# A change to a kernel

A Trainium2 kernel in Tile. Each change is traced through the code before it is run; then its result is given, and at the end why.

## The inputs

From the reference program:

~~~python
D_MODEL = 1024
BATCH = 1
SEQ = 256
DEPTH = 2
CHUNK = 64
N_META = 16
N_A_LAYERS = DEPTH // 2
N_B_LAYERS = DEPTH - N_A_LAYERS
D_RNN = 3 * D_MODEL // 2
N_LRU_BLOCKS = 16
LRU_BLOCK = D_RNN // N_LRU_BLOCKS
LRU_C = 8.0
CONV_A_WIDTH = 4
N_FOX_HEADS = 16
FOX_HEAD_DIM = D_MODEL // N_FOX_HEADS
Q_BLOCK = 128
D_FF = ((8 * D_MODEL // 3 + 255) // 256) * 256
CONV_F_WIDTH = 3
DN_ALPHA = (2 * DEPTH) ** 0.25
DN_BETA = (8 * DEPTH) ** -0.25
LN_EPS = 1e-5
D_FF_2 = 2752
HEAD_DIM = 64
HEAD_SLOTS = 16
NUM_BUCKETS = 32
T5_MAX_EXACT = 16
T5_MAX_DIST = 128
GATHER_Q_BLOCK = 32
RMS_EPS = 1e-6
NEG_INF = -1e30
MLA_HEADS = 8
MLA_NOPE = 64
MLA_ROPE = 32
MLA_V = 64
MLA_Q_LORA = 256
MLA_KV_LORA = 128
ROPE_THETA = 10000.0
NSA_HEADS = 8
NSA_GROUPS = 2
NSA_HPG = NSA_HEADS // NSA_GROUPS
NSA_CMP_LEN = 32
NSA_CMP_STRIDE = 16
NSA_CMP_HID = 256
NSA_SLC_BLOCK = 64
NSA_SLC_TOP = 8
NSA_WINDOW = 512
NSA_FORCED = 1e6
DIL_PAIRS = ((128, 1), (512, 4), (2048, 16))
DIL_HPG = 4
def setup_inputs(seed=0):
    out = dict(first_inputs(seed))
    for name, value in second_inputs(seed + 1).items():
        if name != "x":
            out[name + "_2"] = value
    return out
def setup_inputs(seed=0):
    import zlib
    import numpy as np
    out = dict(_drawn_inputs(seed))
    spreads = {}
    factors = {'a_conv_b': 2.803,
     'a_b_r': 8.0,
     'a_b_i': 8.0,
     'kv_f_b': 3.04,
     'f_conv_b': 6.01,
     'mla_q_norm_g_2': 8.0,
     'mla_kv_norm_g_2': 4.787,
     'mla_qk_g_2': 8.0,
     'nsa_cmp_pe_2': 3.775,
     'nsa_qk_g_2': 8.0,
     'dil_qk_g_2': 8.0,
     'moba_qk_g_2': 8.0}
    for name, (base, spread) in spreads.items():
        noise = np.random.default_rng([zlib.crc32(name.encode()), seed]).standard_normal(out[name].shape)
        drawn = base * np.exp(spread * noise) if base else spread * noise
        out[name] = jnp.asarray(drawn.astype(out[name].dtype))
    for name, factor in factors.items():
        out[name] = (out[name] * factor).astype(out[name].dtype)
    return out
~~~

## The kernel

This version passes the check below. Parts that the changes do not touch are left out, as marked.

~~~python
import math
import concourse.bass as bass
import concourse.tile as tile
from concourse import mybir
F32 = mybir.dt.float32
F32R = mybir.dt.float32r
AF = mybir.ActivationFunctionType
OP = mybir.AluOpType
AX = mybir.AxisListType
PSUM = bass.MemoryType.PSUM
DRAM = bass.MemoryType.DRAM
D = 1024
KC = 8
S = 256
NM = 16
L = S + NM
# ... lines 17 to 21 left out
class Kernel:
    def __init__(self, tc, a, out, dbg=None):
        self.tc, self.nc, self.a, self.out, self.dbg = tc, tc.nc, a, out, dbg
    def tile(self, shape, tag, dt=F32, bufs=None):
        self.n = getattr(self, "n", 0) + 1
        kw = {} if bufs is None else {"bufs": bufs}
        return self.sb.tile(list(shape), dt, tag=tag, name=f"{tag}_{self.n}", **kw)
    def psum(self, tag="s"):
        self.n = getattr(self, "n", 0) + 1
        return self.pp.tile([128, 512], F32, tag=tag, name=f"p{tag}_{self.n}")
# ... lines 32 to 42 left out
        mm(ps, wh, xh, start=start, stop=False)
        mm(ps, wh, xl, start=False, stop=False)
        mm(ps, wl, xh, start=False, stop=stop)
    def raw(self, src, k, w):
        parts = []
        step = min(k, 2048 // w)
        for k0 in range(0, k, step):
# ... lines 50 to 58 left out
            parts.append((k0, kn, t))
        return parts
    def wsplit(self, parts, k, c0, w=128):
# ... lines 62 to 66 left out
    def gemm_in(self, *args, **kw):
        for _ in self.gemm_steps(*args, **kw):
            pass
    def gemm_steps(self, W, cols, xh, xl, n0, n1, epilogue, first=False, tag="g"):
        kmax = W.shape[0] // 128
        for c0, w in cols:
            for m in range(w // 128):
                if m % 2 == 0:
                    b = min(256, w - m * 128)
                    parts = self.raw(W[:, c0 + m * 128 : c0 + m * 128 + b], kmax, b)
                hi, lo = self.wsplit(parts, kmax, (m % 2) * 128)
                if first and m < 4:
                    epilogue(c0 // 128 + m, self.first_tile(hi, lo))
                    yield
# ... lines 81 to 84 left out
                epilogue(c0 // 128 + m, ps)
                yield
    def first_tile(self, hi, lo):
        nc = self.nc
        xh, xl, T, mean, r = self.first
        ps = self.psum("g")[:, : T + 2]
        for k in range(KC):
            self.mm3(ps, hi[:, k, :], lo[:, k, :], xh[:, k, :], xl[:, k, :], k == 0, k == KC - 1)
# ... lines 93 to 99 left out
    def gemm_out(self, W, K, xs, epilogue, load=None, mid=None, before=None):
        nk = -(-K // 128)
        groups = [(k0, min(2, nk - k0)) for k0 in range(0, nk, 2)]
        for half in range(2):
            pss = [self.psum("g") for _ in range(4)]
            rawt = {}
            for k0, kn in groups:
                if k0 % 4 == 0:
# ... lines 108 to 113 left out
                    elif nfull:
                        self.nc.sync.dma_start(
                            t[:, :nfull, :],
                            W[r0 : r0 + nfull * 128, cs].rearrange("(k p) c -> p k c", p=128),
                        )
                    if r0 + nfull * 128 < r1:
                        self.nc.sync.dma_start(t[: r1 - r0 - nfull * 128, nfull, :], W[r0 + nfull * 128 : r1, cs])
# ... lines 121 to 134 left out
                if not last and k0:
                    self.ada(int(K > 2000 and (half, k0) in self.plan["out"]))
# ... lines 137 to 139 left out
                for m in range(4):
# ... lines 141 to 148 left out
                    if last:
                        epilogue(half * 4 + m, pss[m][:, : xh.shape[-1]])
# ... lines 151 to 153 left out
    def stage(self, st, pieces, eng=None):
# ... lines 155 to 165 left out
    def new_x(self, tags=("xh", "xl")):
        self.xh, self.xl = (self.tile([128, KC, L], t, F32R) for t in tags)
    def out_norm(self, W, K, xs, hp, T, gcol, bcol, x0, last=False, early=None, late=None, before=None):
# ... lines 169 to 172 left out
        st = {}
        fh = fl = None
        def open_ahead():
            nonlocal fh, fl
            fh, fl = (self.tile([128, KC, T + 2], t, F32R) for t in early)
# ... lines 178 to 194 left out
        def epi(m, ps):
# ... lines 196 to 226 left out
        self.gemm_out(W, K, xs, epi, mid=mid, before=before)
# ... lines 228 to 240 left out
        for c in range(KC):
            nc.gpsimd.tensor_sub(hp[:, c, :], hp[:, c, :], mb)
        r = self.rsqrt(v, self.eps_ln, 1e-5, T, "m1")
        if early:
            self.first = fh, fl, T, mb, r
# ... lines 246 to 248 left out
        for c0 in range(0, KC, 2):
            for c in (c0, c0 + 1):
                nc.vector.tensor_mul(hp[:, c, :], hp[:, c, :], r)
                g, b = gcol[:, c : c + 1], bcol[:, c : c + 1]
                if last:
                    nc.vector.tensor_scalar(x[:, c, :], hp[:, c, :], g, b, op0=OP.mult, op1=OP.add)
                    self.ahead_x(c)
                    self.squares(c)
# ... lines 257 to 272 left out
    def load_x(self):
        nc, a = self.nc, self.a
        x0 = self.big(0, [128, D])
        x1 = self.big(1, [128, D])
        x2 = self.big(2, [16, D])
# ... lines 278 to 282 left out
        for c in range(KC):
# ... lines 284 to 292 left out
    def busy(self, n):
        ps = self.psum("s")
        for _ in range(n):
            self.nc.tensor.matmul(ps[:, 0:128], self.onesD, self.onesD, start=True, stop=True)
    def recurrent(self):
# ... lines 298 to 347 left out
        def gates(sb):
# ... lines 349 to 355 left out
            for mc_ in range(3):
# ... lines 357 to 365 left out
                for g in range(2):
# ... lines 367 to 371 left out
                    th.append(o)
# ... lines 373 to 392 left out
        W = a["a_w_in"][0]
        blocks = [(0, 128), (128, 128), (256, 256), (512, 512), (1024, 512)]
        self.gemm_in(W, [(DR + c, w) for c, w in blocks], self.xh, self.xl, 0, L, rec_epi)
# ... lines 396 to 400 left out
        after = self.tile([128, 1], "after", bufs=1)
# ... lines 402 to 404 left out
        def gate_epi(m, ps):
            held.append((m, ps))
# ... lines 407 to 422 left out
        self.gemm_in(W, [(0, 512), (512, 256)], self.xh, self.xl, 0, L, gate_epi)
        def before(k0):
            if 2 <= k0 < 8:
                self.gemm_in(W, [(512 + k0 * 128, 256)], self.xh, self.xl, 0, L, gate_epi, tag="s")
# ... lines 427 to 445 left out
    def conv_ffn(self, layer):
# ... lines 447 to 452 left out
        T = L if full else S
# ... lines 454 to 460 left out
        W = a["f_w_in"][layer]
# ... lines 462 to 477 left out
        for c0 in range(0, DF1, 256):
            w = min(256, DF1 - c0)
            pg = self.raw(W[:, c0 : c0 + w], KC, w)
            pv = self.raw(W[:, DF1 + c0 : DF1 + c0 + w], KC, w)
            for j in range(w // 128):
                ys = []
                for parts, m in ((pg, c0 // 128 + j), (pv, 22 + c0 // 128 + j)):
                    hi, lo = self.wsplit(parts, KC, j * 128)
                    if c0 == 0:
                        ps = self.first_tile(hi, lo)
                    else:
                        ps = self.psum("g")[:, :N]
                        for k in range(KC):
                            self.mm3(ps, hi[:, k, :], lo[:, k, :], self.xh[:, k, n0:n1], self.xl[:, k, n0:n1], k == 0, k == KC - 1)
                    ys.append(conv(m, ps))
# ... lines 493 to 497 left out
            self.ada(int(c0 // 256 in self.plan["conv"]))
            if full and c0 // 256 in (0, 3, 6):
                next(bias, None)
# ... lines 501 to 508 left out
    def fox(self):
        nc, a = self.nc, self.a
        W = a["kv_w"]
        kT = self.big(0, [128, 8, L])
        qT = self.big(1, [128, 8, 258])
        V = self.big(2, [128, 2, D])
        VX = self.big(3, [128, 2, D])
# ... lines 516 to 540 left out
        def sg_epi(i, ps):
# ... lines 542 to 545 left out
            gated.append((m, y))
        def gate(n):
            while gated and gated[0][0] < n:
                m, y = gated.pop(0)
                nc.gpsimd.tensor_mul(y, y, O[:, m, :])
                self.split(oh[:, m, :], ol[:, m, :], y)
                last[0] = y
        for g in range(2):
            if g == 0:
                self.gemm_in(W, [(0, 512)], self.xh, self.xl, 0, L, k_epi, True)
# ... lines 556 to 560 left out
                wf = self.tile([128, KC, 16], "wf", bufs=1)
                nc.sync.dma_start(wf, W[:, 2048:2064].rearrange("(k p) c -> p k c", p=128))
# ... lines 563 to 565 left out
                for k in range(KC):
                    nc.tensor.matmul(ps[:16, :L], wf[:, k, :], self.x[:, k, :], start=k == 0, stop=k == KC - 1)
# ... lines 568 to 592 left out
                        nc.vector.tensor_sub(cr[b + 32 : b + 48, o0 : o0 + n], cc[:, :n], cr[b : b + 16, o0 : o0 + n])
                O = self.tile([128, 8, 258], "xh")
                oh = self.tile([128, 8, 258], "xl", F32R)
                ol = self.big(6, [128, 8, 258], F32R)
                pmTs = [self.tile([64, 256], f"m{2 + i}", bufs=1) for i in range(2)]
                for t in pmTs:
                    nc.gpsimd.memset(t, 0.0)
            if g == 0:
                self.gemm_in(Wq, [(0, 512)], self.xh, self.xl, 14, L, q_epi)
            self.gemm_in(W, [(1024 + 512 * g, 512)], self.xh, self.xl, 0, L, v_epi)
            vb(g)
            jobs = []
            for c in range(4 * g, 4 * g + 4):
                jobs += self.fox_pair(c, qT, kT, V, vbd, cr, eh, cmask, pmTs[c % 2], O)
            if g == 0:
                steps = (
# ... lines 609 to 620 stand in the diff
        for _ in sg:
            pass
        gate(8)
        self.warm(last[0])
        hp = self.big(0, [128, 8, 258])
        ln = self.col_ln
        self.out_norm(a["b_w_out"][0], D, lambda k: (oh[:, k, :], ol[:, k, :]), hp, 258, ln[:, 8:16], ln[:, 24:32], 14, early=("B1", "B2"))
    def fox_first(self, qT, kT, vM, cc, selL, maskL, O):
        nc = self.nc
        qb = self.tile([128, 8, 32], "e")
        qf = qb.rearrange("p c j -> p (c j)")
        nc.vector.memset(qb, 0.0)
        nc.vector.tensor_copy(self.diag(qf[0:64], 0), qT[0:64, :, 0:2])
        nc.vector.tensor_copy(self.diag(qf[64:128], 2), qT[64:128, :, 0:2])
        ps = self.psum("s")
        for c in range(KC):
            nc.tensor.matmul(ps[:32, :16], qb[:, c, :], kT[:, c, 0:16], start=c == 0, stop=False)
        nc.tensor.matmul(ps[:32, :16], selL, cc[:, 0:16], start=False, stop=True)
        yield
        pl = self.tile([32, 16], "e")
        st = self.tile([32, 2], "st")
        self.softmax(pl, ps[:32, :16], maskL, st[:, 0:1], st[:, 1:2])
        nc.vector.tensor_scalar_mul(pl, pl, st[:, 1:2])
        yield
# ... lines 645 to 648 left out
        yield
        ps = self.psum("s")
        for c in range(KC):
# ... lines 652 to 654 left out
    def fox_pair(self, c, qT, kT, V, vbd, cr, eh, cmask, pmT, O):
        nc = self.nc
        ctx = {}
        def S(hh):
# ... lines 659 to 667 left out
            st = self.tile([128, 4], "st")
# ... lines 669 to 698 left out
        return [(None, lambda hh=hh: S(hh), lambda hh=hh: F(hh), Vs if hh else None) for hh in range(2)]
# ... lines 700 to 709 left out
    def ada(self, n):
        nc, a = self.nc, self.a
        if n:
            self.ada_late()
        for _ in range(min(n, 72 - self.ada_i)):
            l, b = divmod(self.ada_i // 2, 18)
            k0 = 4 * (self.ada_i % 2)
            self.ada_i += 1
            t = self.tile([128, 4, 512], "raw")
            nc.sync.dma_start(
                t, a["ada_w_2"][l, k0 * 128 : (k0 + 4) * 128, b * 512 : b * 512 + 512].rearrange("(k p) c -> p k c", p=128)
            )
            if k0 == 0:
                self.ada_sum = self.tile([128, 512], "p")
            s = self.ada_sum
            for k in range(4):
                c = self.cact[:, k0 + k : k0 + k + 1]
                if k0 + k == 0:
                    nc.vector.tensor_scalar_mul(s, t[:, 0, :], c)
                else:
                    nc.vector.scalar_tensor_tensor(s, t[:, k, :], c, s, op0=OP.mult, op1=OP.add)
            if k0 == 0:
                continue
            self.late.append((self.ada_i + 1, 18 * l + b, lambda l=l, b=b, s=s: self.ada_sums(l, b, s)))
    def ada_sums(self, l, b, s):
# ... lines 735 to 741 left out
        nc.scalar.activation(e, ps[:, 0:128], AF.Copy, scale=float(D))
        def columns():
            ps = self.psum("s")
            self.transpose(ps[:, 0:128], e)
            nc.vector.tensor_add(
                self.mod[l][:, 4 * b : 4 * b + 4],
# ... lines 748 to 750 left out
        self.late.append((self.ada_i + 1, 18 * l + b, columns))
    def ada_late(self, unit=0):
        while self.late:
            k = next((k for k, (due, u, f) in enumerate(self.late) if u < unit or self.ada_i >= due), None)
# ... lines 755 to 757 left out
    def scales(self, l, n):
        self.ada((l * 3 + n + 1) * 12 - self.ada_i)
        self.ada_late((l * 3 + n + 1) * 6)
        mod = self.mod[l]
        G = self.tile([128, 8], "G")
        g0 = 64 + (l * 3 + n) * 8
        self.nc.vector.scalar_tensor_tensor(
            G, mod[:, n * 24 + 8 : n * 24 + 16], 1.0, self.col_ln[:, g0 : g0 + 8], op0=OP.add, op1=OP.mult
        )
        return G, mod[:, n * 24 : n * 24 + 8]
    def ahead(self, l, f):
# ... lines 769 to 771 left out
        xh, xl = (self.tile([128, KC, S + 2], t, F32R) for t in tags)
        b = sh.unsqueeze(2).to_broadcast([128, KC, 2])
        nc.vector.tensor_copy(xh[:, :, S:], b)
        nc.vector.tensor_sub(xl[:, :, S:], b, xh[:, :, S:])
        self.pre = G, sh, xh, xl, tags
    def ahead_x(self, m):
        G, sh, xh, xl, _ = self.pre
        x = self.X[:, m, :]
        self.nc.scalar.activation(xh[:, m, :S], x, AF.Copy, scale=G[:, m : m + 1])
        self.nc.vector.scalar_tensor_tensor(xl[:, m, :S], x, G[:, m : m + 1], xh[:, m, :S], op0=OP.mult, op1=OP.subtract)
    def modulate(self, G, sh, tags):
        nc = self.nc
        xh, xl = (self.tile([128, KC, S], t, F32R) for t in tags)
        ms = self.psum("s")
        for i, q in enumerate(self.sq):
            nc.tensor.matmul(ms[:, :S], self.onesD, q, start=i == 0, stop=i == len(self.sq) - 1)
        self.sq = []
        r = self.rsqrt(ms[:, :S], self.eps_rms, 1e-6, S, "m4")
        for c0 in range(0, KC, 2):
            t = self.tile([128, 2, S], "p")
            nc.vector.tensor_mul(t, self.X[:, c0 : c0 + 2, :], r.unsqueeze(1).to_broadcast([128, 2, S]))
# ... lines 793 to 800 left out
    def squares(self, m):
        q = self.tile([128, S], "e")
        self.nc.scalar.activation(q, self.X[:, m, :], AF.Square)
        if m == 0 or m > 5:
            self.sq.append(q)
        else:
            self.nc.gpsimd.tensor_add(self.sq[0], self.sq[0], q)
    def residual(self, gate, then):
        nc = self.nc
        if isinstance(then, tuple):
            self.ahead(*then)
        def epi(m, ps):
            x = self.X[:, m, :]
            nc.vector.scalar_tensor_tensor(x, ps, gate[:, m : m + 1], x, op0=OP.mult, op1=OP.add)
            if isinstance(then, tuple):
                self.ahead_x(m)
            if then:
                self.squares(m)
        return epi
    def swiglu(self, l, f):
# ... lines 821 to 824 left out
        nc.vector.tensor_scalar_mul(gate, self.mod[l][:, 48 * f + 16 : 48 * f + 24], 0.5)
        gb = {}
        def gs(k):
            rows = 64 if k == 21 else 128
            if k // 8 not in gb:
                gb[k // 8] = [
                    self.tile([128, 8, S], t, F32R) for t in (("B0", "B3"), ("B1", "B5"), ("B2", tags[1]))[k // 8]
# ... lines 832 to 834 left out
        W = a["ffn_w_in_2"][l, f]
        for c0 in range(0, DF2, 256):
            w = min(256, DF2 - c0)
            pa = self.raw(W[:, c0 : c0 + w], KC, w)
            pb = self.raw(W[:, DF2 + c0 : DF2 + c0 + w], KC, w)
            for j in range(-(-w // 128)):
                jw = min(128, w - j * 128)
                if jw == 128:
                    ops = [self.wsplit(p, KC, j * 128) for p in (pa, pb)]
                else:
                    hi = self.tile([128, KC, 128], "wh", F32R)
                    lo = self.tile([128, KC, 128], "wl", F32R)
# ... lines 847 to 854 left out
                for hi, lo in ops:
                    p = self.psum("g")[:, : xh.shape[-1]]
                    for k in range(KC):
                        self.mm3(p, hi[:, k, :], lo[:, k, :], xh[:, k, :], xl[:, k, :], k == 0, k == KC - 1)
                    ps.append(p)
                y = self.tile([128, S], "e")
                if c0 == 0:
                    v = self.tile([128, S], "e")
                    b = self.tile([128, 2], "ns")
                    for i, u in enumerate((y, v)):
                        nc.vector.tensor_copy(b[:, i : i + 1], ps[i][:, S : S + 1])
                        nc.vector.tensor_mul(u, ps[i][:, :S], r)
                    nc.scalar.activation(y, y, AF.Silu, bias=b[:, 0:1])
                    nc.vector.scalar_tensor_tensor(y, v, b[:, 1:2], y, op0=OP.add, op1=OP.mult)
                    hi, lo = gs(j)
                    self.split(hi, lo, y, lo_eng="pool")
                    continue
                nc.scalar.activation(y[:jw], ps[0][:jw], AF.Silu)
                if jw == 128:
                    nc.vector.tensor_mul(y, y, ps[1])
                else:
                    v = self.tile([128, S], "e")
                    nc.gpsimd.memset(v, 0.0)
                    nc.vector.tensor_copy(v[:jw], ps[0][jw : 2 * jw])
                    nc.vector.tensor_mul(y[:jw], y[:jw], v[:jw])
                hi, lo = gs(c0 // 128 + j)
                self.split(hi, lo, y[:jw], lo_eng="pool")
# ... lines 882 to 888 stand in the diff
        parts = self.raw(W[:, c0 : c0 + w] if len(W.shape) == 2 else W, k_n, w)
        for k0, kn, t in parts:
            for j0 in range(0, kn, step):
                jn = min(step, kn - j0)
                hi = self.tile([128, jn, w], "wh", F32R)
                lo = self.tile([128, jn, w], "wl", F32R)
                self.split(hi, lo, t[:, j0 : j0 + jn, :])
                for tt in range(2):
                    ts_ = slice(tt * 128, tt * 128 + 128)
                    for j in range(jn):
                        k = k0 + j0 + j
                        st, sp = k == 0, k == k_n - 1
# ... lines 901 to 906 stand in the diff
        nc = self.nc
        n = st.shape[-1]
        y = self.tile([128, n], "ns")
        t = self.tile([128, n], "ns")
        nc.scalar.activation(y, st, AF.Abs_reciprocal_sqrt, bias=self.eps_rms, scale=1.0)
        nc.vector.scalar_tensor_tensor(t, st, 1e-6, y, op0=OP.add, op1=OP.mult)
        nc.vector.scalar_tensor_tensor(t, t, -0.5, y, op0=OP.mult, op1=OP.mult)
        nc.vector.scalar_tensor_tensor(st, t, 1.5, y, op0=OP.add, op1=OP.mult)
    def head_ms(self, st, x):
        nc = self.nc
        sq = self.tile([128, x.shape[1], x.shape[2]], "p")
        nc.scalar.activation(sq, x, AF.Square, scale=x.shape[2] ** -0.5)
        nc.vector.tensor_reduce(out=st, in_=sq, op=OP.add, axis=AX.X)
    def pipeline(self, jobs, fill=None):
        n = len(jobs)
        for i in range(-2, n + 3):
# ... lines 923 to 929 stand in the diff
        P = self.tile([128, 384], "p")
        st = self.tile([128, 4], "st")
        for i, (sl, b) in enumerate(((slice(0, 128), b0), (slice(128, 384), b1))):
            mx, rd = st[:, 2 * i : 2 * i + 1], st[:, 2 * i + 1 : 2 * i + 2]
            self.softmax(P[:, sl], ps[:, sl], b, mx, rd)
            if gates is None:
                nc.vector.tensor_scalar_mul(P[:, sl], P[:, sl], rd)
            else:
                nc.vector.tensor_scalar(P[:, sl], P[:, sl], rd, gates[i], op0=OP.mult, op1=OP.mult)
        return P
    def flip_probs(self, P):
        return self.flip3(P[:, 0:128], P[:, 128:256], P[:, 256:384])
    def flip3(self, *srcs):
        ps = self.psum("s")
        for i, s in enumerate(srcs):
# ... lines 945 to 947 left out
        return pt
    def pv(self, ps, V0, V1, pt):
        mm = self.nc.tensor.matmul
        mm(ps[:, 0:128], V0, pt[:, 0:128], start=True, stop=True)
        mm(ps[:, 128:256], V0, pt[:, 128:256], start=True, stop=False)
        mm(ps[:, 128:256], V1, pt[:, 256:384], start=False, stop=True)
    def scores(self, qT, kT):
        ps = self.psum("s")
        mm = self.nc.tensor.matmul
        mm(ps[:, 0:128], qT[:, 0:128], kT[:, 0:128], start=True, stop=True)
        mm(ps[:, 128:384], qT[:, 128:256], kT, start=True, stop=True)
        return ps
    def even_mixer(self, l):
        nc, a = self.nc, self.a
        xh, xl, _ = self.modulate(*self.scales(l, 1), ("xh", "xl"))
# ... lines 963 to 972 stand in the diff
            s = self.tile([128, 3], "st0")
            junk = self.tile([128, 256], "e")
            nc.scalar.activation(junk, z[t][:, 0:256], AF.Square, scale=1.0 / 16, accum_out=s[:, 0:1])
            nc.scalar.activation(junk[:, :128], z[t][:, 256:384], AF.Square, scale=128**-0.5, accum_out=s[:, 1:2])
            nc.scalar.activation(junk[:, :32], z[t][:, 384:416], AF.Square, scale=32**-0.5, accum_out=s[:, 2:3])
            self.rsqrt_narrow(s)
            st.append(s)
        ch, tab = self.mla_low(j, z, st)
        block(928, 512)
        q, kv = self.mla_up(j, ch)
        cmp = self.nsa_compress(j, z)
        block(416, 512)
# ... lines 985 to 1007 stand in the diff
            if k0 < 4:
                nc.sync.dma_start(t, Wo[0:512, cs].rearrange("(k p) c -> p k c", p=128))
# ... lines 1010 to 1016 stand in the diff
        self.split(oh, ol, o, lo_eng="pool")
    def mla_low(self, j, z, st):
        nc, a = self.nc, self.a
        mc = self.col_misc
        rope = self.tile([128, 2, 32], "rope", bufs=1)
        nc.sync.dma_start(rope, a["const_rope"].rearrange("(t p) c -> p t c", p=128))
        gr = self.tile([128, 2, 32], "gr", bufs=1)
        g = a["mla_qk_g_2"][j]
        nc.sync.dma_start(gr, bass.AP(tensor=g.tensor, offset=g.offset + 64, ap=[[0, 128], [96, 2], [1, 32]]))
        tab = self.tile([128, 2, 2, 2, 32], "m5", bufs=1)
        for t in range(2):
            for i in range(2):
                c, s = rope[:, t, 0:16], rope[:, t, 16:32]
                T = tab[:, t, i]
                nc.gpsimd.tensor_mul(T[:, 0, 0:16], c, gr[:, i, 0:16])
# ... lines 1032 to 1051 left out
    def mla_up(self, j, ch):
        nc, a = self.nc, self.a
        q = self.big(3, [128, 2, 768])
        kv = self.big(4, [128, 2, 1024])
        def q_epi(c0, w):
            return lambda t, ps: nc.scalar.copy(q[:, t, c0 : c0 + w], ps)
        def kv_epi(c0, w):
            return lambda t, ps: nc.scalar.copy(kv[:, t, c0 : c0 + w], ps)
        for c0, w in ((0, 512), (512, 256)):
            self.gemm_tm(a["mla_w_uq_2"][j], 2, ch[:, 0:2], ch[:, 3:5], c0, w, q_epi(c0, w))
        for c0, w in ((0, 512), (512, 512)):
            self.gemm_tm(a["mla_w_ukv_2"][j], 1, ch[:, 2:3], ch[:, 5:6], c0, w, kv_epi(c0, w))
        return q, kv
    def mla_norm(self, z, st, q, kv, tab):
        nc = self.nc
        B5 = self.big(5, [128, 2048])
        kf = B5[:, :1536].rearrange("p (t c) -> p t c", t=2)
        for t in range(2):
            q3 = q[:, t, :].rearrange("p (h d) -> p h d", d=96)
            kv3 = kv[:, t, :].rearrange("p (h d) -> p h d", d=128)
            k3 = kf[:, t, :].rearrange("p (h d) -> p h d", d=96)
            s = self.tile([128, 24], "st1")
            self.head_ms(s[:, 0:8], q3[:, :, 0:64])
            self.head_ms(s[:, 8:16], q3[:, :, 64:96])
            self.head_ms(s[:, 16:24], kv3[:, :, 0:64])
            self.rsqrt_narrow(s)
            bc = lambda o, n: s[:, o : o + 8].unsqueeze(2).to_broadcast([128, 8, n])
            nc.vector.tensor_mul(q3[:, :, 0:64], q3[:, :, 0:64], bc(0, 64))
            nc.vector.tensor_mul(k3[:, :, 0:64], kv3[:, :, 0:64], bc(16, 64))
            nc.vector.tensor_mul(q3[:, :, 64:96], q3[:, :, 64:96], bc(8, 32))
            self.rope(q3[:, :, 64:96], q3[:, :, 64:96], tab[:, t, 0], 8)
            kr = self.tile([128, 1, 32], "e")
            nc.vector.tensor_scalar_mul(kr[:, 0, :], z[t][:, 384:416], st[t][:, 2:3])
# ... lines 1085 to 1091 stand in the diff
        nc.sync.dma_start(cm, a["const_causal"])
        jobs = []
        for c in range(4):
            ctx = {}
            def Ts(c=c, ctx=ctx):
                qk = self.tile([96, 2, 2, 256], ("wh", "wl")[c % 2])
                for n, src, perm, gain in (("q", q, self.J, mc[0:96, 9:10]), ("k", kf, self.ident, None)):
                    ps = self.psum("s")
                    for i in range(2):
                        for t in range(2):
                            o = i * 256 + t * 128
                            nc.tensor.transpose(
                                ps[:96, o : o + 128], src[:, t, (2 * c + i) * 96 : (2 * c + i) * 96 + 96], perm
                            )
                    x = qk[:, 0 if n == "q" else 1]
                    xf = x.rearrange("p i n -> p (i n)")
                    if gain is not None:
                        nc.scalar.activation(xf, ps[:96, :], AF.Copy, scale=gain)
                    else:
                        nc.vector.tensor_copy(xf, ps[:96, :])
                    ctx[n] = x
            def Ss(i, c=c, ctx=ctx):
                ps = self.scores(ctx["q"][:, i, :], ctx["k"][:, i, :])
                ctx[i] = self.attn_probs(ps, cm[:, 128:256], cm)
            def Fs(i, c=c, ctx=ctx):
                ctx["pt", i] = self.flip_probs(ctx[i])
            def Vs(c=c, ctx=ctx):
                po = self.psum("s")
# ... lines 1120 to 1126 stand in the diff
    def rope(self, out, x, tab, h):
        nc = self.nc
        t1 = self.tile([128, h, 32], "e")
        t2 = self.tile([128, h, 32], "e")
        b = lambda i, sl: tab[:, i, sl].unsqueeze(1).to_broadcast([128, h, sl.stop - sl.start])
        lo, hi, al = slice(0, 16), slice(16, 32), slice(0, 32)
        nc.vector.tensor_mul(t1, x, b(0, al))
        nc.vector.tensor_mul(t2[:, :, lo], x[:, :, hi], b(1, lo))
        nc.vector.tensor_mul(t2[:, :, hi], x[:, :, lo], b(1, hi))
        nc.vector.tensor_add(out, t1, t2)
    def nsa_compress(self, j, z):
        nc, a = self.nc, self.a
        mc = self.col_misc
        con = self.tile([128, 264], "m2", bufs=1)
        nc.sync.dma_start(con, a["const_nsa"])
# ... lines 1142 to 1145 left out
        for i, zc in enumerate((928, 1056)):
# ... lines 1147 to 1160 left out
            Xcs.append(Xc)
        yield
        ws = []
        for i in range(2):
            for h in range(2):
# ... lines 1166 to 1168 left out
                ws.append(t)
# ... lines 1170 to 1182 left out
        yield
# ... lines 1184 to 1196 left out
        kv = self.tile([32, 2, 64], "e")
        nc.vector.tensor_scalar_mul(kv.rearrange("p i d -> p (i d)"), ps[:32, 0:128], 0.5)
        s = self.tile([128, 1], "st2")
        junk = self.tile([32, 64], "e")
        nc.vector.memset(s, 1.0)
        nc.scalar.activation(junk, kv[:, 0, :], AF.Square, scale=0.125, accum_out=s[:32])
        self.rsqrt_narrow(s)
        yield
        nc.vector.tensor_scalar_mul(kv[:, 0, :], kv[:, 0, :], s[:32])
        bd3 = bd.rearrange("p (g d) -> p g d", g=2)
        kb = self.tile([32, 2, 64], "e")
        nc.vector.tensor_mul(kb, bd3, kv[:, 0:1, :].to_broadcast([32, 2, 64]))
        vb = self.tile([32, 2, 64], "m4", bufs=1)
        nc.vector.tensor_mul(vb, bd3, kv[:, 1:2, :].to_broadcast([32, 2, 64]))
        ps = self.psum("s")
        self.transpose(ps[:, :32], kb.rearrange("p g d -> p (g d)"))
# ... lines 1213 to 1219 stand in the diff
        nc.sync.dma_start(T, self.toeplitz(0, 8))
        B6 = self.big(6, [128, 2048])
        F = B6[:, :1536].rearrange("p (i n) -> p i n", i=6)
        gt = []
        pct = []
        vb = [None]
        def side():
            pk = self.psum("s")
            for t in range(2):
                y = self.tile([128, 512], "p")
                nc.vector.tensor_mul(
                    y.rearrange("p (c g d) -> p g c d", c=4, g=2),
                    z[t][:, 416:928].rearrange("p (g c d) -> p g c d", g=2, c=4),
                    st[t][:, 0:8].rearrange("p (g c) -> p g c", g=2).unsqueeze(3).to_broadcast([128, 2, 4, 64]),
                )
# ... lines 1235 to 1245 left out
            yield
            for t in range(2):
# ... lines 1248 to 1254 left out
                gt.append(g)
            yield
            kcb, vb[0], valid = next(cmp)
            yield
# ... lines 1259 to 1272 left out
            yield
# ... lines 1274 to 1288 left out
            yield
            for c2 in range(2):
# ... lines 1291 to 1296 left out
                pc = (spare, B6[:, 1536:])[c2][:32]
                nc.vector.tensor_copy(pc, ps[:32, :])
                pct.extend([pc[:, 0:256], pc[:, 256:512]])
        jobs = []
        mm = nc.tensor.matmul
        for c in range(4):
            ctx = {}
            for g in range(2):
                for b in range(2):
                    def Ss(c=c, g=g, b=b, ctx=ctx):
                        h = g * 4 + c
                        r = slice(64 * g, 64 * g + 64)
                        ps = self.scores(F[r, c, :], F[r, 4 + b, :])
                        gg = [gt[t][:, h * 3 + 1 + b : h * 3 + 2 + b] for t in range(2)]
                        ctx[g, b] = self.attn_probs(ps, T[:, h, 128:256], T[:, h, :], gg)
                    def Fs(g=g, b=b, ctx=ctx):
                        ctx["pt", g, b] = self.flip_probs(ctx[g, b])
                    def Vs(c=c, g=g, b=b, ctx=ctx):
                        if g == 0 and b == 0:
                            ctx["po"] = self.psum("g")
                        po = ctx["po"]
                        o = po[64 * g : 64 * g + 64, 0:256]
                        pt = ctx["pt", g, b]
                        vs = slice((1312, 1568)[b] + 64 * g, (1312, 1568)[b] + 64 * g + 64)
                        mm(o, z[0][:, vs], pt[:, 0:256], start=b == 0, stop=False)
# ... lines 1322 to 1328 stand in the diff
        nc, a = self.nc, self.a
        xh, xl, _ = self.modulate(*self.scales(l, 1), ("xh", "xl"))
        j = l // 2
        mc = self.col_misc
        v = self.big(0, [128, 2, 1024])
        qT = self.big(3, [128, 8, 256])
        kT = self.big(4, [128, 8, 256])
        T1 = self.big(5, [128, 8, 256])
        T2 = self.big(6, [128, 8, 256])
        O = self.big(1, [128, 4, S])
        nc.sync.dma_start(T1, self.toeplitz(8, 8))
        nc.sync.dma_start(T2[:, 0:4, :], self.toeplitz(16, 4))
        nc.sync.dma_start(T2[:, 4:8, :], self.toeplitz(4, 4))
        W = a["od_w_in_2"][j]
        def norm(x, n):
            s = self.tile([128, 8], "st1")[:, 0:n]
            xx = x.rearrange("p (h d) -> p h d", d=64)
            self.head_ms(s, xx)
            self.rsqrt_narrow(s)
# ... lines 1348 to 1359 left out
        def block(src, done):
            z = [None, None]
            def epi(t, ps):
                z[t] = done(t, ps)
            self.gemm_tm(src, KC, xh, xl, 0, 384, epi)
            return z
# ... lines 1366 to 1376 left out
        def cols(base, pp):
            return W[:, base : base + 768].rearrange("k (g s c) -> k g s c", s=2, c=128)[:, :, pp, :]
        for pp in range(2):
            cs = [pp, 2 + pp, 4 + pp]
            z = block(cols(0, pp), qk(6))
            flips(qT, cs, z, 0, self.J, mc[:, 5:6])
            z = block(cols(768, pp), qk(6))
            flips(kT, cs, z, 0, self.ident, None)
            block(cols(1536, pp), keep(384 * pp))
            self.dilated(pp, qT, kT, v, T1, T2, O)
        z = block(W[:, 2304:2688], qk(6))
# ... lines 1388 to 1395 left out
        z = block(W[:, 2688:3072], last)
        flips(kT, [7], z, 0, self.ident, None)
        o8 = self.tile([128, 8, 256], "xl", F32R)
        for pp in range(2):
            self.split(o8[:, pp, :], o8[:, 4 + pp, :], O[:, pp, :], lo_eng="pool")
        jobs = []
        for pp in range(2):
            ctx = {}
            def Ss(i, pp=pp, ctx=ctx):
                r = slice(64 * i, 64 * i + 64)
                Th = T2[:, 4 + 2 * pp + i, :]
                ps = self.scores(qT[r, 6 + pp, :], kT[r, 6 + pp, :])
                ctx[i] = self.attn_probs(ps, Th[:, 128:256], Th)
            def Fs(i, ctx=ctx):
                ctx["pt", i] = self.flip_probs(ctx[i])
            def Vs(pp=pp, ctx=ctx):
                po = self.psum("s")
                for i in range(2):
                    vs = slice(768 + (2 * pp + i) * 64, 832 + (2 * pp + i) * 64)
                    self.pv(po[64 * i : 64 * i + 64, 0:256], v[:, 0, vs], v[:, 1, vs], ctx["pt", i])
# ... lines 1416 to 1422 stand in the diff
    def dilated(self, pp, qT, kT, v, T1, T2, O):
        nc = self.nc
        pts, Ps = [], []
        for i in range(2):
            r = slice(64 * i, 64 * i + 64)
            s0 = self.psum("s")
            s1 = [self.psum("g"), self.psum("g")]
            P0 = self.tile([128, 3, 128], "p")
            P1 = self.tile([128, 3, 256], "wh")
            st = self.tile([128, 2, 3], "st4")
            for g in range(3):
                c = 2 * g + pp
                h = g * 4 + 2 * pp + i
                Th = T1[:, h, :] if h < 8 else T2[:, h - 8, :]
                a0 = s0[:, g * 128 : g * 128 + 128]
# ... lines 1438 to 1451 left out
            Ps.append((P0, P1))
        for P0, P1 in Ps:
            pts.append([self.flip3(P0[:, g, :], P1[:, g, 0:128], P1[:, g, 128:256]) for g in range(3)])
        po = self.psum("s")
        mm = nc.tensor.matmul
        for i in range(2):
            o = po[64 * i : 64 * i + 64, 0:256]
# ... lines 1459 to 1466 left out
        nc.scalar.copy(O[:, pp, :], po[:, 0:256])
    def t5(self):
# ... lines 1469 to 1474 left out
        oh, e = both[:33], both[64:80]
        nc.sync.dma_start(oh, a["const_t5"].rearrange("p (i c) -> p i c", i=4))
        yield
        for i in range(4):
            ps = self.psum("s")
            nc.tensor.matmul(ps[:16, :384], tab, oh[:, i, :], start=True, stop=True)
            nc.scalar.copy(e[:, i, :], ps[:16, :384])
        yield
# ... lines 1483 to 1497 left out
    def setup(self):
# ... lines 1499 to 1503 left out
        nc.vector.memset(self.onesD, 1.0 / D)
# ... lines 1505 to 1511 left out
        self.x = self.tile([128, KC, L], "x", bufs=1)
# ... lines 1513 to 1517 left out
        st = self.tile([128, 128], "e")
# ... lines 1519 to 1525 left out
    def load_columns2(self):
# ... lines 1527 to 1529 left out
        sa, sb = (self.tile([128, 4, 128], "p") for _ in range(2))
        self.staged = []
        def put(dst, name, pieces):
            self.staged.append((name, dst, self.stage(dst, pieces)))
# ... lines 1534 to 1538 left out
        for l in range(2):
            put((sa, sb)[l][:, 3], f"ada{l}", [r(a["ada_b_2"][l])])
# ... lines 1541 to 1551 left out
        self.staged.append(("misc", misc, 51))
    def finish_columns(self):
# ... lines 1554 to 1557 left out
        self.col_ada = [col[f"ada{l}"] for l in range(2)]
# ... lines 1559 to 1564 left out
        self.mod = [self.tile([128, 72], f"mod{l}", bufs=1) for l in range(2)]
# ... lines 1566 to 1570 left out
    def run(self, upto=99):
        tc, a = self.tc, self.a
        with (
            tc.tile_pool(name="sb", bufs=1) as self.sb,
            tc.tile_pool(name="ps", bufs=1, space=PSUM) as self.pp,
            tc.tile_pool(name="dram", bufs=1, space=DRAM) as self.dp,
        ):
            orig = self.tile
            bufs = {"raw": 5, "wh": 5, "wl": 5, "e": 9, "p": 5, "pt": 3, "st": 8, "G": 4, "ns": 8, "st0": 2, "st1": 4, "st4": 3, "st5": 3}
            pb = {"g": 4, "s": 4}
            def tile_(shape, tag, dt=F32, bufs_=None, **kw):
                b = kw.get("bufs", bufs_)
                if b is None:
                    b = bufs.get(tag, 1)
                return orig(shape, tag, dt, b)
            self.tile = tile_
            self.n = 0
            self.plan = {
# ... lines 1589 to 1597 stand in the diff
                return self.pp.tile([128, 512], F32, tag="p" + tag, name=f"p{tag}_{self.n}", bufs=pb[tag])
            self.psum = psum
            self.setup()
            self.load_x()
            self.load_columns()
            self.recurrent()
            self.dump("h1", self.x)
            if upto <= 1:
                return
            self.conv_ffn(0)
            self.dump("h2", self.x)
            if upto <= 2:
                return
            self.fox()
            self.dump("h3", self.x[:, :, 14:])
            if upto <= 3:
# ... lines 1614 to 1632 left out
def constants():
# ... lines 1634 to 1659 left out
    ang = np.arange(S, dtype=np.float32)[:, None] * inv[None, :]
# ... lines 1661 to 1691 left out
def kernel(**inputs):
# ... lines 1693 to 1698 left out
    args = {
        n[3:]: nc.dram_tensor(n, v.shape, mybir.dt.from_np(v.dtype), kind="ExternalInput").ap() for n, v in arrays.items()
    }
    out = nc.dram_tensor("out_0", (1, S, D), F32, kind="ExternalOutput").ap()
    with tile.TileContext(nc) as tc:
        Kernel(tc, args, out).run()
    r = run_bass_kernel_spmd(nc, [arrays], core_ids=[0])
    return r.results[0]["out_0"]
~~~

## The check

Each version is built for the chip and then run in the instruction-level simulator with its race detector on. The run must end, and the outputs must be finite and agree with the reference within bounds. A version can fail by a data race, a semaphore race, a deadlock, NaN or inf, wrong values, a read of memory that it has not written, or a refusal by the build. The simulator fills memory that was never written with NaN and refuses most reads of bytes that still belong to an earlier tile. Tile gives a tile its slot at its first write; tiles of one tag take their slots in the order in which the code first writes them, while other ready work may be reordered; a deadlock over slots is found when the kernel is built.

## Change 1, to the kernel above

~~~diff
--- before.py
+++ after.py
@@ -609,12 +609,13 @@
                     self.gemm_steps(W, [(512, 512)], self.xh, self.xl, 0, L, k_epi),
                     self.gemm_steps(Wq, [(512, 512)], self.xh, self.xl, 14, L, q_epi),
                 )
-                self.pipeline(jobs, lambda i: next(steps[i // 4], None))
+                self.pipeline(jobs, lambda i: 0 <= i < 8 and next(steps[i // 4], None))
         first = self.fox_first(qT, kT, vM, cc, selL, maskL, O)
         sg = self.gemm_steps(Wq, [(1024, 512), (1536, 512)], self.xh, self.xl, 14, L, sg_epi)
         def fill(i):
-            next(first, None)
-            next(sg, None)
+            if i >= 0:
+                next(first, None)
+                next(sg, None)
             if i > 2:
                 gate(3 + i // 2)
         self.pipeline(jobs, fill)
@@ -882,7 +883,10 @@
             self.ada(int(c0 // 256 in self.plan["swiglu"]))
         self.warm(v)
         self.gemm_out(a["ffn_w_out_2"][l, f], DF2, gs, self.residual(gate, {(0, 0): True, (0, 1): (1, 0), (1, 0): True}.get((l, f))))
-    def gemm_tm(self, W, k_n, xh, xl, c0, w, epilogue):
+    def gemm_tm(self, *args):
+        for _ in self.gemm_tm_steps(*args):
+            pass
+    def gemm_tm_steps(self, W, k_n, xh, xl, c0, w, epilogue):
         nc = self.nc
         ps = [self.psum("g")[:, :w] for _ in range(2)]
         step = 2
@@ -901,6 +905,7 @@
                         nc.tensor.matmul(ps[tt], xh[:, k, ts_], hi[:, j, :], start=st, stop=False)
                         nc.tensor.matmul(ps[tt], xh[:, k, ts_], lo[:, j, :], start=False, stop=False)
                         nc.tensor.matmul(ps[tt], xl[:, k, ts_], hi[:, j, :], start=False, stop=sp)
+                yield
         for tt in range(2):
             epilogue(tt, ps[tt])
     def rsqrt_narrow(self, st):
@@ -923,7 +928,7 @@
             for stage, at in ((0, i + 2), (1, i), (2, i - 2), (3, i - 3)):
                 if 0 <= at < n and jobs[at][stage]:
                     jobs[at][stage]()
-            if fill and 0 <= i < n:
+            if fill:
                 fill(i)
     def attn_probs(self, ps, b0, b1, gates=None):
         nc = self.nc
@@ -963,10 +968,13 @@
         j = l // 2
         W = a["ev_w_in_2"][j]
         z = [self.big(0, [128, 1720]), self.big(1, [128, 1720])]
-        def block(c0, w):
+        def steps(c0, w):
             def epi(t, ps):
                 nc.scalar.copy(z[t][:, c0 : c0 + w], ps)
-            self.gemm_tm(W, KC, xh, xl, c0, w, epi)
+            return self.gemm_tm_steps(W, KC, xh, xl, c0, w, epi)
+        def block(c0, w):
+            for _ in steps(c0, w):
+                pass
         block(0, 416)
         st = []
         for t in range(2):
@@ -985,23 +993,29 @@
         next(cmp)
         kf, spare = self.mla_norm(z, st, q, kv, tab)
         next(cmp)
-        block(1440, 280)
-        next(cmp)
-        oh = self.tile([128, KC, S], "xh", F32R)
-        ol = self.tile([128, KC, S], "xl", F32R)
-        st = []
-        for t in range(2):
-            s = self.tile([128, 12], "st1")
-            self.head_ms(s[:, 0:8], z[t][:, 416:928].rearrange("p (h d) -> p h d", d=64))
-            self.head_ms(s[:, 8:10], z[t][:, 1184:1312].rearrange("p (h d) -> p h d", d=64))
-            self.head_ms(s[:, 10:12], z[t][:, 1440:1568].rearrange("p (h d) -> p h d", d=64))
-            self.rsqrt_narrow(s)
-            st.append(s)
-        side, nsa = self.nsa_jobs(z, st, oh, ol, cmp, spare)
-        mla = self.mla_jobs(q, kf, kv, oh, ol)
+        o, st = [], []
+        def squares():
+            for t in range(2):
+                s = self.tile([128, 12], "st1")
+                self.head_ms(s[:, 0:8], z[t][:, 416:928].rearrange("p (h d) -> p h d", d=64))
+                self.head_ms(s[:, 8:10], z[t][:, 1184:1312].rearrange("p (h d) -> p h d", d=64))
+                self.head_ms(s[:, 10:12], z[t][:, 1440:1568].rearrange("p (h d) -> p h d", d=64))
+                self.rsqrt_narrow(s)
+                st.append(s)
+        side, nsa = self.nsa_jobs(z, st, o, cmp, spare)
+        mla = self.mla_jobs(q, kf, kv, o)
+        rest = steps(1440, 280)
         def fill(i):
-            next(side, None)
-            self.ada(self.plan["even"][i])
+            next(rest, None)
+            if i == 0:
+                next(cmp)
+            if i == 2:
+                for _ in rest:
+                    pass
+                squares()
+                o.extend(self.tile([128, KC, S], t, F32R) for t in ("xh", "xl"))
+            if i > 2:
+                next(side, None)
         self.pipeline(mla + nsa, fill)
         Wo = a["ev_w_out_2"][j]
         def rawload(t, k0, nfull, cs):
@@ -1010,7 +1024,7 @@
             else:
                 nc.sync.dma_start(t[0:64], Wo[512:768, cs].rearrange("(k p) c -> p k c", p=64))
                 nc.sync.dma_start(t[64:128], Wo[768:1024, cs].rearrange("(k p) c -> p k c", p=64))
-        self.gemm_out(Wo, D, lambda k: (oh[:, k, :], ol[:, k, :]), self.residual(self.mod[l][:, 40:48], (l, 1)), rawload)
+        self.gemm_out(Wo, D, lambda k: (o[0][:, k, :], o[1][:, k, :]), self.residual(self.mod[l][:, 40:48], (l, 1)), rawload)
     def put_o(self, oh, ol, ps):
         o = self.tile([128, S], "e")
         self.nc.vector.tensor_copy(o, ps)
@@ -1085,7 +1099,7 @@
             self.rope(kr, kr, tab[:, t, 1], 1)
             nc.gpsimd.tensor_copy(k3[:, :, 64:96], kr.to_broadcast([128, 8, 32]))
         return kf, B5[:, 1536:]
-    def mla_jobs(self, q, kf, kv, oh, ol):
+    def mla_jobs(self, q, kf, kv, o2):
         nc, a = self.nc, self.a
         mc = self.col_misc
         cm = self.tile([128, 256], "m1", bufs=1)
@@ -1120,7 +1134,7 @@
                 for i in range(2):
                     v = slice((2 * c + i) * 128 + 64, (2 * c + i) * 128 + 128)
                     self.pv(po[64 * i : 64 * i + 64, 0:256], kv[:, 0, v], kv[:, 1, v], ctx["pt", i])
-                self.put_o(oh[:, c, :], ol[:, c, :], po[:, 0:256])
+                self.put_o(o2[0][:, c, :], o2[1][:, c, :], po[:, 0:256])
             for i in range(2):
                 jobs.append((None if i else Ts, lambda i=i, f=Ss: f(i), lambda i=i, f=Fs: f(i), Vs if i else None))
         return jobs
@@ -1213,7 +1227,7 @@
         kcb = self.tile([128, 32], "kcb")
         nc.vector.tensor_copy(kcb, ps[:, :32])
         yield kcb, vb, valid
-    def nsa_jobs(self, z, st, oh, ol, cmp, spare):
+    def nsa_jobs(self, z, st, o2, cmp, spare):
         nc, a = self.nc, self.a
         mc = self.col_misc
         T = self.big(2, [128, 8, 256])
@@ -1322,7 +1336,7 @@
                         mm(o[:, 128:256], z[1][:, vs], pt[:, 256:384], start=False, stop=False)
                         if g == 1 and b == 1:
                             mm(po[:, 0:256], vb[0].rearrange("p g d -> p (g d)"), pct[c], start=False, stop=True)
-                            self.put_o(oh[:, 4 + c, :], ol[:, 4 + c, :], po[:, 0:256])
+                            self.put_o(o2[0][:, 4 + c, :], o2[1][:, 4 + c, :], po[:, 0:256])
                     jobs.append((None, Ss, Fs, Vs))
         return side(), jobs
     def odd_mixer(self, l):
@@ -1416,7 +1430,7 @@
                 self.put_o(o8[:, 2 + pp, :], o8[:, 6 + pp, :], po[:, 0:256])
             for i in range(2):
                 jobs.append((None, lambda i=i, f=Ss: f(i), lambda i=i, f=Fs: f(i), Vs if i else None))
-        self.pipeline(jobs, lambda i: self.ada(self.plan["moba"][i]))
+        self.pipeline(jobs)
         self.gemm_out(
             a["od_w_out_2"][j], 512, lambda k: (o8[:, k, :], o8[:, 4 + k, :]), self.residual(self.mod[l][:, 40:48], (l, 1))
         )
@@ -1589,9 +1603,6 @@
                 "conv": (3, 5, 7, 9),
                 "swiglu": range(9),
                 "out": ((0, 8), (0, 12), (0, 16), (0, 20), (1, 4), (1, 8), (1, 12), (1, 16)),
-                "fox": [0] * 8,
-                "even": [0] * 24,
-                "moba": [0] * 4,
             }
             def psum(tag="s"):
                 self.n += 1
~~~

### Trace

1. The hunks in order.
- `fox`: both fills get a guard on `i`; steps on "g" banks.
- `gemm_tm` becomes a wrapper over the generator `gemm_tm_steps`, which yields after each `j0` group; tags "raw", "wh", "wl", two "g" banks.
- `pipeline`: `fill(i)` now runs for every `i` in `range(-2, n + 3)`.
- `even_mixer`: `steps` returns the generator. `block(1440, 280)`, the third `next(cmp)`, the `st1` statistics and the "xh"/"xl" output tiles move into `fill`. `side` steps at `i > 2`.
- `gemm_out`, `mla_jobs`, `nsa_jobs` read the list `o` instead of `oh, ol`.
- `odd_mixer` loses its fill; three plan entries go.

2. Removed `ada` calls. The plans "even" and "moba" are all zeros. In `ada(0)`, `if n:` is false and `range(min(0, ...))` is empty, so no instruction and no wait goes with them. No printed line reads `plan["fox"]`.

3. `fox` guards. With 4 pairs of 2 jobs, n = 8. The first fill is guarded by `0 <= i < 8`, which equals the old condition, so `steps[i // 4]` stays in 0..1.
The second fill now also runs at i = 8, 9, 10. Before, `sg` gave 8 steps at i = 0..7, which is all 8 of its m values, so the extra `next(sg, None)` calls are empty. `first` has yields at three printed places, so at most about 4 steps; it is spent by i = 7.
`gate(3 + i // 2)` becomes gate(7), gate(7), gate(8). Is `O[:, m, :]` written first? `Vs` sits on odd jobs, and stage 3 runs at `i - 3`, so jobs 1, 3, 5, 7 run at i = 4, 6, 8, 10. Stages run before `fill(i)` in the same trip. At i = 8, chunk 6 is written and gate(7) pops m < 7. At i = 10, chunk 7 is written and gate(8) pops m = 7. The writer precedes the reader in both trips.

4. Count of yields in `rest`. `raw` uses `step = min(8, 2048 // 280) = 7`, so the parts are (0, 7) and (7, 1). With `step = 2`, `j0` runs 0, 2, 4, 6 in the first part and 0 in the second: 5 yields. The `next(rest)` calls fall at i = -2 (k 0,1), -1 (k 2,3), 0 (k 4,5), 1 (k 6), 2 (k 7). At i = 2, `for _ in rest` runs the epilogue, which writes `z[t][:, 1440:1720]`. The flags `k == 0` and `k == k_n - 1` are unchanged.

5. Two open accumulation groups across yields. `ps` takes two "g" tiles, each `[128, 512]` fp32, one bank each. Between yields the MLA stages `Ts`, `scores` and `flip3` use `psum("s")`, a different tag. Can another matmul with `start=True` clear the bits of an open group? The Trainium skill, "PSUM — Partial Sum Buffer", states that a first matmul clears the written-bits only in the bank holding its output, so "s" work leaves the "g" banks intact.
`next(cmp)` at i = 0 is the one other user. Its body (lines 1170 to 1182, or 1184 to 1196) is left out. If it took "g" tiles, two of the four slots are free.

6. Readers of `z[:, 1440:1720]`. `squares()` reads `z[t][:, 1440:1568]` directly after the epilogue at i = 2. `side()` is a generator, so its body starts at i = 3, where it reads `st[t]`, filled at i = 2. NSA `Vs` reads `z[0][:, 1568...]` from job 8 onward, at i ≥ 11. Does `next(cmp)` at i = 0 read these columns? It used to follow `block(1440, 280)`. The printed compress lines read `z` at `(928, 1056)` before the first `yield`, which are columns 928..1183 from `block(928, 512)`. The third step's lines are left out; no printed line there reads `z`.

7. The list `o`. It is extended at i = 2. The first `put_o` is MLA `Vs` on job 1 at i = 4, so `o2[0]` exists by then. The new "xh"/"xl" tiles have one slot each, held by `modulate`'s `xh, xl`. Their last readers are the k = 7 matmuls traced at i = 2, which depend on nothing traced later. The first write at i = 4 waits for that release, and no cycle forms.

8. Schedule of `side`. The printed body has 5 yields, so 6 segments, at i = 3..8; before they ran at i = 0..5. NSA jobs are 8..23. Stage 0 is `None`, and `Ss` of job 8 runs at i = 8, before `fill(8)`. It reads `F` (segment 1, i = 3) and `gt` (segment 2, i = 4). `vb[0]` is set at i = 5. `pct` is filled in segment 6 at i = 8, and `pct[0]` is first read by `Vs` of job 11 at i = 14.
Segment 5 at i = 7 also precedes job 8. Lines 1235 to 1245, 1259 to 1272 and 1274 to 1288 are left out, so further yields cannot be counted. `next(cmp)` at i = 5 is the fourth call, as before, and reaches `yield kcb, vb, valid`.

9. "wh"/"wl" slots (5 each). `Ts` takes `qk` from "wh" for c = 0, 2 and from "wl" for c = 1, 3, at i = -2, 0, 2, 4.
The order on "wh": qk0, hi0, hi1, hi2, hi3, qk2, hi4. qk2 is the sixth tile. It needs qk0 released (last reader `Ss` job 1 at i = 1) or hi0 released (read at i = -2). Both are traced before i = 2.
The order on "wl": lo0, lo1, qk1, lo2, lo3, lo4, qk3. lo4 follows lo0, and qk3 follows lo1; the readers of both are already traced. No tile waits on a later write of its own tag.

10. "raw" slots (5). `nsa_compress` loads four tiles `ws` in its second step; their tag line is left out. If it is "raw", they hold 4 slots until their last reader in that step. `rest` then wants 2 tiles at i = -2. Part (0, 7) takes the fifth slot. Part (7, 1) waits for a release, and its first reader is the split at i = 2. The second compress step, before the pipeline, reads `ws` and does not depend on that DMA, and part 0 is freed after i = 1. The old order had the same six tiles, and the route through part 0 still exists.

11. "s", "p" and "st1" slots.
- "st1" (4): two tiles from `mla_norm` plus two from `squares`.
- "p" (5): `P` of job j is written at i = j and read at i = j + 2, so at most three are live. `head_ms` tiles are read at once by `tensor_reduce`. `side`'s `y` tiles come at i = 3, beside three `P`, which makes 5.
- "s": a compress tile could be held from i = 0 to i = 5, while `Ts`, `scores`, `flip3` and `po` are each released within their stage. The deciding lines are left out. The line `ps[:32, 0:128]` is read before the next printed `yield`.

No tile shape grows, so space is unchanged.

12. Weighing. No printed line gives a certain fault. Every moved read has a writer traced earlier, the open "g" groups share no bank, and the slot orders have releases that come from earlier work. The possible faults lie in unseen lines: a slot cycle on "raw", "p" or "s" found at build time, or extra yields in `side` that delay `gt` past i = 8. The riskiest new access is `squares()` reading `z[t][:, 1440:1568]`, closed by `for _ in rest: pass` just above it. The version is expected to pass.

Verdict before the run: it passes the check (chance of passing: 70 in 100).

### Result

The version passed the check.

## Why change 1 passed

A near version read memory that it had not written, or went out of bounds:

~~~text
RuntimeError: Attempt to read data for sbuf tensor B0_1629_11527 (id: 1248) accessed memory that's potentially conflicting with
  - B0_1324_9256 (line 28, 
~~~

From that version to this one:

~~~diff
--- before.py
+++ after.py
@@ -1011,4 +1011,6 @@
                 next(cmp)
             if i == 2:
+                for _ in rest:
+                    pass
                 squares()
                 o.extend(self.tile([128, KC, S], t, F32R) for t in ("xh", "xl"))
~~~

The easiest break was `squares()`, whose `self.head_ms(s[:, 10:12], z[t][:, 1440:1568]...)` needs the epilogue of `steps(1440, 280)`. `raw` uses `min(8, 2048 // 280) = 7`, giving parts (0, 7) and (7, 1). With `step = 2` these give 4 + 1 = 5 yields. The `next(rest, None)` calls at i = -2, -1, 0, 1, 2 stop at the fifth yield, which is still before `for tt in range(2): epilogue(tt, ps[tt])`.

The rule comes from the code: lines after a generator's last `yield` are traced only when it is resumed once more. `for _ in rest: pass` resumes it at i = 2, so the `nc.scalar.copy` into `z[t][:, 1440:1720]` is traced before `squares()` reads it.

The near version lacks those two lines, so its epilogue is traced at i = 3, after `squares()`. The read of columns 1440:1568 then has no earlier writer under the tile's own name. The message reports a read of `B0_1629_11527` that conflicts with `B0_1324_9256`. The first is likely `z[0] = self.big(0, [128, 1720])`, and the second an earlier tile in the same slot. The reader is likely the `Square` activation in `head_ms`; the message names no instruction. On a chip that read would likely return stale bytes (not run).

The trace in hindsight. The forecast was right. Steps 4 and 6 decided it, and step 12 named the closing line.

Step 6, "reads `z[0][:, 1568...]` from job 8 onward", is false: job 8 has b = 0 and reads from column 1312; column 1568 is first read by job 9, at i = 12.

Step 11, "beside three `P`, which makes 5", is false: job 1's `P` is read before `fill(3)`, leaving two, so 4.

Steps 5 and 6 call the third compress step left out, which is only partly true: by the printed yields it starts at line 1184, and its tail, from `kv = self.tile([32, 2, 64], "e")` to `self.rsqrt_narrow(s)`, is printed.

Steps 3, 5, 6, 8, 10 and 11 rested partly on left-out lines; step 10's "reads `ws`" was a guess. The result settles the slot-cycle and extra-yield doubts for the build and simulator.

To carry over. When a blocking GEMM becomes a generator stepped from a pipeline fill, count its yields against the `next` calls. Check that the epilogue after the last `yield` is traced before the first reader of its output columns.
